# A change to a kernel

A Trainium2 kernel in Tile for eight cores. Each change is traced through the code before it is run; then its result is given, and at the end why.

## The inputs

From the reference program:

~~~python
D_MODEL = 1024
BATCH = 1
SEQ = 512
DEPTH = 2
N_HEADS = 16
HEAD_DIM = D_MODEL // N_HEADS
D_FF = -(-8 * D_MODEL // (3 * 256)) * 256
N_A_LAYERS = DEPTH // 2
N_B_LAYERS = DEPTH - N_A_LAYERS
BLOCK = 128
ROPE_THETA = 10000.0
NORM_EPS = 1e-6
DILATED_BRANCHES = ((128, 1), (512, 4), (2048, 16))
kernel_name = "yoco_stickbreak_dilated_hybrid"
_drawn_inputs = setup_float32
def setup_float32(seed: int = 0) -> dict:
    key = jax.random.key(0)
    ks = jax.random.split(key, 14)
    d, f = D_MODEL, D_FF
    nrm = lambda k, shape, fan: jax.random.normal(k, shape, jnp.float32) * fan ** -0.5
    gain = lambda k, shape: 1.0 + 0.02 * jax.random.normal(k, shape, jnp.float32)
    return {
        "x": jax.random.normal(ks[0], (BATCH, SEQ, d), jnp.float32),
        "norm_mix": gain(ks[1], (DEPTH, d)),
        "w_qkv_a": nrm(ks[2], (N_A_LAYERS, d, 3 * d), d),
        "w_o_a": nrm(ks[3], (N_A_LAYERS, d, d), d),
        "norm_kv": gain(ks[4], (d,)),
        "w_kv": nrm(ks[5], (d, 2 * d), d),
        "w_q_b": nrm(ks[6], (N_B_LAYERS, d, d), d),
        "w_o_b": nrm(ks[7], (N_B_LAYERS, d, d), d),
        "norm_ffn": gain(ks[8], (DEPTH, d)),
        "w_gate": nrm(ks[9], (DEPTH, d, f), d),
        "w_up": nrm(ks[10], (DEPTH, d, f), d),
        "w_down": nrm(ks[11], (DEPTH, f, d), f),
        "norm_final": gain(ks[12], (d,)),
    }
def setup_float32(seed=0):
    import zlib
    import numpy as np
    out = dict(_drawn_inputs(seed))
    spreads = {}
    factors = {'norm_mix': 3.496, 'norm_kv': 8.0, 'norm_ffn': 3.107, 'norm_final': 2.889}
    for name, (base, spread) in spreads.items():
        noise = np.random.default_rng([zlib.crc32(name.encode()), seed]).standard_normal(out[name].shape)
        drawn = base * np.exp(spread * noise) if base else spread * noise
        out[name] = __import__('jax').numpy.asarray(drawn.astype(out[name].dtype))
    for name, factor in factors.items():
        out[name] = (out[name] * factor).astype(out[name].dtype)
    return out
def setup_inputs():
    return {k: jnp.asarray(v).astype(jnp.bfloat16) for k, v in setup_float32(0).items()}
~~~

## The kernel

This version passes the check below.

~~~python
import numpy as np
import concourse.bass as bass
from concourse import mybir
BF = mybir.dt.bfloat16
F16 = mybir.dt.float16
F32 = mybir.dt.float32
AF = mybir.ActivationFunctionType
ALU = mybir.AluOpType
AX = mybir.AxisListType
S, D, FF, P = 512, 1024, 2816, 128
NB = 4
FS = FF // 8
EPS = 1e-6
CORES = ("core_a", "core_b", "hbm")
def input_shard_spec():
    return {
        "x": (None, None, CORES),
        "w_o_a": (None, None, CORES),
        "w_o_b": (None, None, CORES),
        "w_q_b": (None, None, CORES),
        "norm_ffn": (None, CORES),
        "norm_final": (CORES,),
        "w_gate": (None, None, CORES),
        "w_up": (None, None, CORES),
        "w_down": (None, CORES, None),
    }
def _tables():
    i = np.arange(P)
    ident = np.eye(P)
    perm = np.zeros((P, P))
    for m in range(P):
        if m % 64 < 32:
            perm[m + 32, m] = -1.0
        else:
            perm[m - 32, m] = 1.0
    inv = 10000.0 ** (-np.arange(0, 64, 2) / 64.0)
    ang = np.arange(S)[None, :] * inv[i % 32][:, None]
    cos, sin = np.cos(ang), np.sin(ang)
    j = np.arange(S)
    maskr = (j[None, :] <= 127 - i[:, None]).astype(np.float64)
    t16 = np.concatenate([ident, perm, cos, sin, maskr], axis=1).astype(np.float16)
    jj = j % P
    rel = j // P
    d = rel[None, :] * P + i[:, None] - jj[None, :]
    c = ((d >= 0) & (d <= 128)).astype(int) + ((d >= 0) & (d % 4 == 0)) + ((d >= 0) & (d % 16 == 0))
    lnc = np.where(c > 0, 8.0 * np.log(np.maximum(c, 1)), -1e30)
    lnc = np.concatenate([lnc[:, r * P : (r + 1) * P] for r in (3, 2, 1, 0)], axis=1)
    return t16, lnc.astype(np.float32)
def kernel(tc, ins, outs):
    nc = tc.nc
    out = outs[0]
    pid = nc.partition_id()
    t16_np, lnc_np = _tables()
    t16_d = nc.inline_tensor(t16_np, name="tab16")
    lnc_d = nc.inline_tensor(lnc_np, name="tablnc")
    ALL = [list(range(8))]
    with (
        tc.sbuf_pool(name="w", bufs=1) as wp,
        tc.sbuf_pool(name="x", bufs=1) as xp,
        tc.sbuf_pool(name="t", bufs=2) as tp,
        tc.psum_pool(name="mm", bufs=4) as pm,
        tc.psum_pool(name="at", bufs=2) as pa,
    ):
        x_sb = wp.tile([P, NB, P], BF, name="x_sb")
        nc.sync.dma_start(out=x_sb[:], in_=ins["x"][0].rearrange("(b p) f -> p b f", p=P))
        t16 = wp.tile([P, 128 * 2 + 512 * 3], F16, name="t16")
        nc.scalar.dma_start(out=t16[:, 0:256], in_=t16_d[:, 0:256])
        gv = wp.tile([32, P], BF, name="gv")
        nc.vector.memset(gv[:], 0.0)
        nc.scalar.dma_start(out=gv[0:8, :], in_=ins["norm_kv"].rearrange("(k p) -> k p", p=P))
        nc.scalar.dma_start(out=gv[8:16, :], in_=ins["norm_mix"][1].rearrange("(k p) -> k p", p=P))
        nc.sync.dma_start(out=gv[16:17, :], in_=ins["norm_mix"][0:1, bass.ds(pid * P, P)])
        nc.scalar.dma_start(out=gv[17:19, :], in_=ins["norm_ffn"][:, :])
        nc.scalar.dma_start(out=gv[19:20, :], in_=ins["norm_final"].rearrange("(o p) -> o p", o=1))
        wqkv0 = wp.tile([P, 8, 3, P], BF, name="wqkv0")
        wv0 = ins["w_qkv_a"][0].rearrange("(k p) (t f) -> p k t f", p=P, t=3)
        for t in range(3):
            nc.sync.dma_start(out=wqkv0[:, :, t, :], in_=wv0[:, :, t, bass.ds(pid * P, P)])
        nc.scalar.dma_start(out=t16[:, 1280:1792], in_=t16_d[:, 1280:1792])
        wo, wgu, wd = [], [], []
        for l in range(2):
            wo.append(wp.tile([P, 8, P], BF, name=f"wo{l}"))
            wgu.append(wp.tile([P, 2, 8, 3 * P], BF, name=f"wgu{l}"))
            wd.append(wp.tile([P, 3, D], BF, name=f"wd{l}"))
        wqkv1b = wp.tile([P, 8, 3, P], BF, name="wqkv1b")
        wqkv1 = wp.tile([P, 8, 3, P], F16, name="wqkv1")
        lnc = wp.tile([P, 512], F32, name="lnc")
        def load_ffn(l):
            for m, nm in enumerate(("w_gate", "w_up")):
                src = ins[nm][l].rearrange("(k p) f -> p k f", p=P)
                nc.sync.dma_start(out=wgu[l][:, m, :, 0:256], in_=src[:, :, 0:256])
                nc.sync.dma_start(out=wgu[l][:, m, :, 256:384], in_=src[:, :, 224:352])
            dn = ins["w_down"][l]
            nc.gpsimd.memset(wd[l][0:32, 2, :], 0.0)
            nc.sync.dma_start(out=wd[l][:, 0:2, :], in_=dn[0:256, :].rearrange("(j p) f -> p j f", p=P))
            nc.sync.dma_start(out=wd[l][32:128, 2, :], in_=dn[256:352, :])
        nc.sync.dma_start(out=wo[0][:], in_=ins["w_o_a"][0].rearrange("(k p) f -> p k f", p=P))
        load_ffn(0)
        nc.sync.dma_start(out=wqkv1b[:, :, 0, :], in_=ins["w_q_b"][0].rearrange("(k p) f -> p k f", p=P))
        wkv = ins["w_kv"].rearrange("(k p) (t f) -> p k t f", p=P, t=2)
        for t in range(2):
            nc.sync.dma_start(out=wqkv1b[:, :, 1 + t, :], in_=wkv[:, :, t, bass.ds(pid * P, P)])
        nc.sync.dma_start(out=t16[:, 256:1280], in_=t16_d[:, 256:1280])
        nc.sync.dma_start(out=lnc[:], in_=lnc_d[:])
        nc.sync.dma_start(out=wo[1][:], in_=ins["w_o_b"][0].rearrange("(k p) f -> p k f", p=P))
        load_ffn(1)
        ident = t16[:, 0:128]
        perm = t16[:, 128:256]
        cos = t16[:, 256:768]
        sin = t16[:, 768:1280]
        maskr = t16[:, 1280:1792]
        identb = wp.tile([P, P], BF, name="identb")
        nc.vector.tensor_copy(identb[:], ident)
        ones16 = wp.tile([P, P], F16, name="ones16")
        nc.vector.memset(ones16[:], 1.0)
        meanc = wp.tile([P, 1], BF, name="meanc")
        nc.vector.memset(meanc[:], 1.0 / D)
        mhalf = wp.tile([P, 1], F32, name="mhalf")
        nc.vector.memset(mhalf[:], -0.5)
        gps = pa.tile([P, 32], BF, tag="sm", name="gps")
        nc.tensor.transpose(gps[:], gv[:], identb[0:32, 0:32])
        g = wp.tile([P, 32], F32, name="g")
        nc.vector.tensor_copy(g[:], gps[:])
        def scale_w1():
            for k in range(8):
                nc.vector.tensor_scalar(wqkv1[:, k, 0, :], wqkv1b[:, k, 0, :], g[:, 8 + k : 9 + k], None, op0=ALU.mult)
                nc.vector.tensor_scalar(wqkv1[:, k, 1:3, :], wqkv1b[:, k, 1:3, :], g[:, k : k + 1], None, op0=ALU.mult)
        def xt(nm, shape, dt):
            return [xp.tile(shape, dt, name=f"{nm}_{c}") for c in range(NB)]
        hx = [xt(f"hx{i}", [P, 8, P], F16) for i in range(4)]
        st = [xt(f"st{i}", [P, 8, 1], F32) for i in range(5)]
        oall = [xt(f"oa{l}", [P, 8, P], F16) for l in range(2)]
        drv = [xt(f"dr{l}", [P, 8, P], F16) for l in range(2)]
        fin = xt("fin", [P, 8, P], F16)
        h = xt("h", [P, P], F32)
        shared = [t[:] for grp in (*hx, *st, *oall, *drv, fin) for t in grp]
        with tc.collective(replica_groups=ALL, shared_outs=shared, sems=len(shared)) as cc:
            sem_of = {}
            used = [0]
            def xchg(dst, src, **kw):
                s = cc.sems[used[0]]
                used[0] += 1
                inc = cc.remote_dma_broadcast_einops(dst, src, remote_sem=s, **kw)
                cc.wait_inc(s, inc, acquire=[dst])
            def gather(dst, src):
                xchg(dst, src, repeat="R p f -> S p R f")
            def stats(i, c, accum):
                gather(st[i][c][:], accum[:])
                ss = tp.tile([P, 1], F32, name="ss", tag="ss")
                nc.vector.tensor_reduce(ss[:], st[i][c][:].rearrange("p r o -> p (r o)"), axis=AX.X, op=ALU.add)
                rc = tp.tile([P, 1], F32, name="rc", tag="rc", bufs=6)
                nc.gpsimd.tensor_tensor(rc[:], ss[:], mhalf[:], op=ALU.pow)
                return rc
            def rows(rc):
                dg = tp.tile([P, P], F16, name="dg", tag="dg")
                nc.vector.tensor_scalar(dg[:], ident, rc[:, 0:1], None, op0=ALU.mult)
                rp = pa.tile([P, P], F32, name="rp", tag="sm")
                nc.tensor.matmul(rp[:], ones16[:], dg[:], start=True, stop=True)
                rb = tp.tile([P, P], F32, name="rb", tag="rb", bufs=6)
                nc.scalar.activation(rb[:], rp[:], AF.Copy)
                return rb
            def send_norm(i, c, gain):
                hg = tp.tile([P, P], F16, name="hg", tag="hg", bufs=4)
                if gain is None:
                    nc.scalar.activation(hg[:], h[c][:], AF.Copy)
                else:
                    nc.scalar.activation(hg[:], h[c][:], AF.Copy, scale=gain)
                if i < 4:
                    gather(hx[i][c][:], hg[:])
                else:
                    tpz = pa.tile([P, P], F16, name="tpz", tag="sm")
                    nc.tensor.transpose(tpz[:], hg[:], ident)
                    ht = tp.tile([P, P], F16, name="ht", tag="ht")
                    nc.vector.tensor_copy(ht[:], tpz[:])
                    gather(fin[c][:], ht[:])
                sq = tp.tile([P, P], BF, name="sq", tag="sq")
                nc.scalar.activation(sq[:], h[c][:], AF.Square)
                sp = pa.tile([P, 1], F32, name="sp", tag="sm")
                nc.tensor.matmul(sp[:], sq[:], meanc[:], start=True, stop=True)
                sc = tp.tile([P, 1], F32, name="sc", tag="sc")
                nc.vector.tensor_scalar(sc[:], sp[:], EPS / 8, None, op0=ALU.add)
                return stats(i, c, sc)
            qk = [[xp.tile([P, 2, S], F16, name=f"qk{l}")] for l in range(2)]
            vv = [xp.tile([P, NB, P], F16, name=f"v{l}") for l in range(2)]
            def qkv(l, c, rc, rb):
                w = (wqkv0, wqkv1)[l]
                src = hx[0 if l == 0 else 2][c]
                cs = slice(c * P, (c + 1) * P)
                ps = pm.tile([P, 2, P], F32, name="qkp", tag="mm")
                for t in range(2):
                    for k in range(8):
                        nc.tensor.matmul(ps[:, t, :], w[:, k, t, :], src[:, k, :], start=(k == 0), stop=(k == 7))
                pv = pm.tile([P, P], F32, name="vp", tag="mm")
                for k in range(8):
                    nc.tensor.matmul(pv[:], src[:, k, :], w[:, k, 2, :], start=(k == 0), stop=(k == 7))
                rb2 = rb[:].unsqueeze(1).to_broadcast([P, 2, P])
                if l == 0:
                    nc.vector.tensor_tensor(qk[l][0][:, :, cs], ps[:], rb2, op=ALU.mult)
                else:
                    qs = tp.tile([P, 2, P], F16, name="qs", tag="qs")
                    nc.vector.tensor_tensor(qs[:], ps[:], rb2, op=ALU.mult)
                    pr = pm.tile([P, 2, P], F32, name="prot", tag="mm")
                    nc.tensor.matmul(pr[:], perm, qs[:], start=True, stop=True)
                    t1 = tp.tile([P, 2, P], F16, name="t1", tag="t1")
                    nc.vector.tensor_tensor(t1[:], qs[:], cos[:, cs].unsqueeze(1).to_broadcast([P, 2, P]), op=ALU.mult)
                    t2 = tp.tile([P, 2, P], F16, name="t2", tag="t2")
                    nc.vector.tensor_tensor(t2[:], pr[:], sin[:, cs].unsqueeze(1).to_broadcast([P, 2, P]), op=ALU.mult)
                    nc.vector.tensor_tensor(qk[l][0][:, :, cs], t1[:], t2[:], op=ALU.add)
                nc.scalar.activation(vv[l][:, c, :], pv[:], AF.Copy, scale=rc[:, 0:1])
            def attn(l, c):
                N = (c + 1) * P
                q, v = qk[l][0], vv[l]
                op = pa.tile([P, P], F32, name="op", tag="sm")
                for hd in range(2):
                    hs = slice(64 * hd, 64 * hd + 64)
                    z = pa.tile([P, S], F32, name="z", tag="z")
                    nc.tensor.matmul(z[:, 0:N], q[hs, 0, c * P : N], q[hs, 1, 0:N], start=True, stop=True)
                    w = tp.tile([P, S], F16, name="wt", tag="wt")
                    if l == 0:
                        a = tp.tile([P, S], F32, name="a", tag="a")
                        nc.scalar.activation(a[:, 0:N][:, ::-1], z[:, 0:N], AF.Sigmoid, scale=-0.125)
                        sc = tp.tile([P, S + 1], F32, name="scan", tag="scan")
                        nc.gpsimd.memset(sc[:, 0:1], 1.0)
                        nc.vector.tensor_tensor_scan(sc[:, 1 : N + 1], a[:, 0:N], maskr[:, 0:N], 1.0, op0=ALU.mult, op1=ALU.max)
                        nc.vector.tensor_tensor(w[:, 0:N][:, ::-1], sc[:, 0:N], sc[:, 1 : N + 1], op=ALU.subtract)
                    else:
                        a = tp.tile([P, S], F32, name="a", tag="a")
                        m = tp.tile([P, 1], F32, name="m", tag="m")
                        nc.vector.tensor_tensor_reduce(
                            out=a[:, 0:N], in0=z[:, 0:N], in1=lnc[:, S - N : S], scale=-0.125, scalar=3e38,
                            op0=ALU.add, op1=ALU.min, accum_out=m[:],
                        )
                        pe = tp.tile([P, S], F16, name="pe", tag="pe")
                        den = tp.tile([P, 1], F32, name="den", tag="den")
                        nc.scalar.activation(pe[:, 0:N], a[:, 0:N], AF.Exp, bias=m[:], scale=-1.0, accum_out=den[:])
                        rd = tp.tile([P, 1], F32, name="rd", tag="rd")
                        nc.vector.reciprocal(rd[:], den[:])
                        nc.vector.tensor_scalar(w[:, 0:N], pe[:, 0:N], rd[:, 0:1], None, op0=ALU.mult)
                    wtp = pa.tile([P, NB, P], F16, name="wtp", tag="z")
                    for kb in range(c + 1):
                        nc.tensor.transpose(wtp[:, kb, :], w[:, kb * P : (kb + 1) * P], ident)
                    wts = tp.tile([P, NB, P], F16, name="wts", tag="wts")
                    nc.scalar.activation(wts[:, 0 : c + 1, :], wtp[:, 0 : c + 1, :], AF.Copy)
                    for kb in range(c + 1):
                        nc.tensor.matmul(op[hs, :], v[:, kb, hs], wts[:, kb, :], start=(kb == 0), stop=(kb == c))
                o = tp.tile([P, P], F16, name="o", tag="o")
                nc.scalar.activation(o[:], op[:], AF.Copy)
                gather(oall[l][c][:], o[:])
            def proj_o(l, c):
                ps = pm.tile([P, P], F32, name="wop", tag="mm")
                for k in range(8):
                    nc.tensor.matmul(ps[:], wo[l][:, k, :], oall[l][c][:, k, :], start=(k == 0), stop=(k == 7))
                nc.vector.tensor_tensor(h[c][:], ps[:], h[c][:], op=ALU.add)
            def ffn_up(l, c, rb):
                src = hx[1 + 2 * l][c]
                rb3 = rb[:].unsqueeze(1).to_broadcast([P, 3, P])
                pg = pm.tile([P, 3, P], F32, name="pg", tag="mm")
                pu = pm.tile([P, 3, P], F32, name="pu", tag="mm")
                for m, ps in enumerate((pg, pu)):
                    for j in range(3):
                        for k in range(8):
                            nc.tensor.matmul(
                                ps[:, j, :], wgu[l][:, m, k, j * P : (j + 1) * P], src[:, k, :],
                                start=(k == 0), stop=(k == 7),
                            )
                gs = tp.tile([P, 3, P], F16, name="gs", tag="gs")
                nc.vector.tensor_tensor(gs[:], pg[:], rb3, op=ALU.mult)
                th = tp.tile([P, 3, P], F32, name="th", tag="th")
                nc.scalar.activation(th[:], gs[:], AF.Tanh, scale=0.5)
                us = tp.tile([P, 3, P], F16, name="us", tag="us")
                nc.vector.scalar_tensor_tensor(us[:], pu[:], 0.5, rb3, op0=ALU.mult, op1=ALU.mult)
                sl = tp.tile([P, 3, P], F16, name="sl", tag="sl")
                nc.vector.scalar_tensor_tensor(sl[:], th[:], 1.0, gs[:], op0=ALU.add, op1=ALU.mult)
                act = tp.tile([P, 3, P], F16, name="act", tag="act", bufs=4)
                nc.vector.tensor_tensor(act[:], sl[:], us[:], op=ALU.mult)
                return act
            def ffn_down(l, c, act):
                src = xp.tile([P, 8, P], F16, name=f"ds{l}_{c}")
                for half in range(2):
                    ps = pm.tile([P, 4, P], F32, name="pd", tag="mm")
                    for m in range(4):
                        col = (half * 4 + m) * P
                        for j in range(3):
                            nc.tensor.matmul(
                                ps[:, m, :], wd[l][:, j, col : col + P], act[:, j, :], start=(j == 0), stop=(j == 2)
                            )
                    nc.scalar.activation(src[:, half * 4 : half * 4 + 4, :], ps[:], AF.Copy)
                r = drv[l][c]
                xchg(r[:], src[:], rearrange="R p S f -> S p R f")
            def ffn_sum(l, c):
                r = drv[l][c]
                t4 = tp.tile([P, 4, P], F16, name="t4", tag="t4")
                nc.vector.tensor_tensor(t4[:], r[:, 0:4, :], r[:, 4:8, :], op=ALU.add)
                t2 = tp.tile([P, 2, P], F16, name="t2s", tag="t2s")
                nc.vector.tensor_tensor(t2[:], t4[:, 0:2, :], t4[:, 2:4, :], op=ALU.add)
                t1 = tp.tile([P, P], F32, name="t1s", tag="t1s")
                nc.vector.tensor_tensor(t1[:], t2[:, 0, :], t2[:, 1, :], op=ALU.add)
                nc.vector.tensor_tensor(h[c][:], t1[:], h[c][:], op=ALU.add)
            C = range(NB)
            rcs, rbs = {}, {}
            for c in C:
                px = pa.tile([P, P], BF, name="px", tag="sm")
                nc.tensor.transpose(px[:], x_sb[:, c, :], identb[:])
                nc.vector.tensor_copy(h[c][:], px[:])
                rcs[0, c] = send_norm(0, c, g[:, 16:17])
            for l in range(2):
                i = 2 * l
                for c in C:
                    rbs[i, c] = rows(rcs[i, c])
                    qkv(l, c, rcs[i, c], rbs[i, c])
                if l == 0:
                    scale_w1()
                for c in C:
                    attn(l, c)
                for c in C:
                    proj_o(l, c)
                    rcs[i + 1, c] = send_norm(i + 1, c, g[:, 17 + l : 18 + l])
                acts = {}
                for c in C:
                    rbs[i + 1, c] = rows(rcs[i + 1, c])
                    acts[c] = ffn_up(l, c, rbs[i + 1, c])
                for c in C:
                    ffn_down(l, c, acts[c])
                for c in C:
                    ffn_sum(l, c)
                    if l == 0:
                        rcs[2, c] = send_norm(2, c, None)
                    else:
                        rcs[4, c] = send_norm(4, c, g[:, 19:20])
            for c in C:
                ob = tp.tile([P, D], BF, name="ob", tag="ob")
                nc.vector.tensor_scalar(ob[:], fin[c][:].rearrange("p r f -> p (r f)"), rcs[4, c][:, 0:1], None, op0=ALU.mult)
                nc.sync.dma_start(out=out[0][c * P : (c + 1) * P, :], in_=ob[:])
~~~

## The check

Each version is built for the chip and then run in the instruction-level simulator with its race detector on. The run must end, and the outputs must be finite and agree with the reference within bounds. A version can fail by a data race, a semaphore race, a deadlock, NaN or inf, wrong values, a read of memory that it has not written, or a refusal by the build. The simulator fills memory that was never written with NaN and refuses most reads of bytes that still belong to an earlier tile. Tile gives a tile its slot at its first write; tiles of one tag take their slots in the order in which the code first writes them, while other ready work may be reordered; a deadlock over slots is found when the kernel is built.

## Change 1, to the kernel above

~~~diff
--- before.py
+++ after.py
@@ -46,6 +46,13 @@
     lnc = np.where(c > 0, 8.0 * np.log(np.maximum(c, 1)), -1e30)
     lnc = np.concatenate([lnc[:, r * P : (r + 1) * P] for r in (3, 2, 1, 0)], axis=1)
     return t16, lnc.astype(np.float32)
+SCRIPT = """
+x00 x01 x02 x03
+Q00 Q01 Z00 Q02 T00 Z01 V00 Q03 T01 Z02 V01 W00 T02 S10 V02 W01 Z03 S11 G00 W02 T03 S12 V03 G01 W03 S13 D00 G02 D01 G03
+K00 K01 K02 K03 K10 K11 K12 K13 F00 D02 S20 F01 D03 S21 F02
+Q10 R10 F03 S22 Q11 R11 Z10 S23 Q12 R12 T10 Z11 V10 Q13 R13 T11 Z12 V11 W10 T12 S30 V12 W11 Z13 S31 G10 W12 T13 S32 V13 G11 W13 S33
+D10 G12 D11 G13 F10 D12 S40 F11 D13 S41 O00 F12 S42 O01 F13 S43 O02 O03
+"""
 def kernel(tc, ins, outs):
     nc = tc.nc
     out = outs[0]
@@ -54,55 +61,68 @@
     t16_d = nc.inline_tensor(t16_np, name="tab16")
     lnc_d = nc.inline_tensor(lnc_np, name="tablnc")
     ALL = [list(range(8))]
+    E = mybir.EngineType
+    def after(inst, *deps):
+        for d in deps:
+            tc.add_manual_dep(
+                inst.ins, d.ins.name,
+                mybir.DependencyInfo(mybir.DependencyClass.Sync, mybir.DependencyReason.DATA), reason="pace the loads",
+            )
     with (
         tc.sbuf_pool(name="w", bufs=1) as wp,
         tc.sbuf_pool(name="x", bufs=1) as xp,
         tc.sbuf_pool(name="t", bufs=2) as tp,
-        tc.psum_pool(name="mm", bufs=4) as pm,
-        tc.psum_pool(name="at", bufs=2) as pa,
+        tc.psum_pool(name="mm", bufs=3) as pm,
+        tc.psum_pool(name="at", bufs=1) as pa,
     ):
+        t16 = wp.tile([P, 128 * 2 + 512 * 3], F16, name="t16")
         x_sb = wp.tile([P, NB, P], BF, name="x_sb")
         nc.sync.dma_start(out=x_sb[:], in_=ins["x"][0].rearrange("(b p) f -> p b f", p=P))
-        t16 = wp.tile([P, 128 * 2 + 512 * 3], F16, name="t16")
         nc.scalar.dma_start(out=t16[:, 0:256], in_=t16_d[:, 0:256])
         gv = wp.tile([32, P], BF, name="gv")
         nc.vector.memset(gv[:], 0.0)
-        nc.scalar.dma_start(out=gv[0:8, :], in_=ins["norm_kv"].rearrange("(k p) -> k p", p=P))
-        nc.scalar.dma_start(out=gv[8:16, :], in_=ins["norm_mix"][1].rearrange("(k p) -> k p", p=P))
         nc.sync.dma_start(out=gv[16:17, :], in_=ins["norm_mix"][0:1, bass.ds(pid * P, P)])
         nc.scalar.dma_start(out=gv[17:19, :], in_=ins["norm_ffn"][:, :])
         nc.scalar.dma_start(out=gv[19:20, :], in_=ins["norm_final"].rearrange("(o p) -> o p", o=1))
+        nc.scalar.dma_start(out=gv[0:8, :], in_=ins["norm_kv"].rearrange("(k p) -> k p", p=P))
+        nc.scalar.dma_start(out=gv[8:16, :], in_=ins["norm_mix"][1].rearrange("(k p) -> k p", p=P))
         wqkv0 = wp.tile([P, 8, 3, P], BF, name="wqkv0")
-        wv0 = ins["w_qkv_a"][0].rearrange("(k p) (t f) -> p k t f", p=P, t=3)
-        for t in range(3):
-            nc.sync.dma_start(out=wqkv0[:, :, t, :], in_=wv0[:, :, t, bass.ds(pid * P, P)])
-        nc.scalar.dma_start(out=t16[:, 1280:1792], in_=t16_d[:, 1280:1792])
-        wo, wgu, wd = [], [], []
-        for l in range(2):
-            wo.append(wp.tile([P, 8, P], BF, name=f"wo{l}"))
-            wgu.append(wp.tile([P, 2, 8, 3 * P], BF, name=f"wgu{l}"))
-            wd.append(wp.tile([P, 3, D], BF, name=f"wd{l}"))
+        wo = [wp.tile([P, 8, P], BF, name=f"wo{l}") for l in range(2)]
+        wgu = [wp.tile([P, 2, 8, FS], BF, name=f"wgu{l}") for l in range(2)]
+        wd = [wp.tile([P, 3, D], BF, name=f"wd{l}") for l in range(2)]
         wqkv1b = wp.tile([P, 8, 3, P], BF, name="wqkv1b")
         wqkv1 = wp.tile([P, 8, 3, P], F16, name="wqkv1")
         lnc = wp.tile([P, 512], F32, name="lnc")
+        paced = []
+        def load(dst, src, depth=2):
+            d = nc.sync.dma_start(out=dst, in_=src)
+            if depth and len(paced) >= depth:
+                after(d, paced[-depth])
+            paced.append(d)
+        def rows_of(ap):
+            return ap.rearrange("(k p) f -> p k f", p=P)
         def load_ffn(l):
             for m, nm in enumerate(("w_gate", "w_up")):
-                src = ins[nm][l].rearrange("(k p) f -> p k f", p=P)
-                nc.sync.dma_start(out=wgu[l][:, m, :, 0:256], in_=src[:, :, 0:256])
-                nc.sync.dma_start(out=wgu[l][:, m, :, 256:384], in_=src[:, :, 224:352])
+                src = rows_of(ins[nm][l])
+                for q in range(2):
+                    load(wgu[l][:, m, 4 * q : 4 * q + 4, :], src[:, 4 * q : 4 * q + 4, :])
             dn = ins["w_down"][l]
             nc.gpsimd.memset(wd[l][0:32, 2, :], 0.0)
-            nc.sync.dma_start(out=wd[l][:, 0:2, :], in_=dn[0:256, :].rearrange("(j p) f -> p j f", p=P))
-            nc.sync.dma_start(out=wd[l][32:128, 2, :], in_=dn[256:352, :])
-        nc.sync.dma_start(out=wo[0][:], in_=ins["w_o_a"][0].rearrange("(k p) f -> p k f", p=P))
+            load(wd[l][:, 0:2, :], rows_of(dn[0:256, :]))
+            load(wd[l][32:128, 2, :], dn[256:352, :])
+        wv0 = ins["w_qkv_a"][0].rearrange("(k p) (t f) -> p k t f", p=P, t=3)
+        for t in range(3):
+            load(wqkv0[:, :, t, :], wv0[:, :, t, bass.ds(pid * P, P)], 0)
+        nc.scalar.dma_start(out=t16[:, 1280:1792], in_=t16_d[:, 1280:1792])
+        load(wo[0][:], rows_of(ins["w_o_a"][0]))
         load_ffn(0)
-        nc.sync.dma_start(out=wqkv1b[:, :, 0, :], in_=ins["w_q_b"][0].rearrange("(k p) f -> p k f", p=P))
+        load(wqkv1b[:, :, 0, :], rows_of(ins["w_q_b"][0]))
         wkv = ins["w_kv"].rearrange("(k p) (t f) -> p k t f", p=P, t=2)
         for t in range(2):
-            nc.sync.dma_start(out=wqkv1b[:, :, 1 + t, :], in_=wkv[:, :, t, bass.ds(pid * P, P)])
-        nc.sync.dma_start(out=t16[:, 256:1280], in_=t16_d[:, 256:1280])
-        nc.sync.dma_start(out=lnc[:], in_=lnc_d[:])
-        nc.sync.dma_start(out=wo[1][:], in_=ins["w_o_b"][0].rearrange("(k p) f -> p k f", p=P))
+            load(wqkv1b[:, :, 1 + t, :], wkv[:, :, t, bass.ds(pid * P, P)])
+        load(t16[:, 256:1280], t16_d[:, 256:1280])
+        load(lnc[:], lnc_d[:])
+        load(wo[1][:], rows_of(ins["w_o_b"][0]))
         load_ffn(1)
         ident = t16[:, 0:128]
         perm = t16[:, 128:256]
@@ -117,14 +137,17 @@
         nc.vector.memset(meanc[:], 1.0 / D)
         mhalf = wp.tile([P, 1], F32, name="mhalf")
         nc.vector.memset(mhalf[:], -0.5)
-        gps = pa.tile([P, 32], BF, tag="sm", name="gps")
-        nc.tensor.transpose(gps[:], gv[:], identb[0:32, 0:32])
+        scan = [wp.tile([P, S + 1], F32, name=f"scan{i}") for i in range(3)]
+        for t in scan:
+            nc.vector.memset(t[:, 0:1], 1.0)
         g = wp.tile([P, 32], F32, name="g")
-        nc.vector.tensor_copy(g[:], gps[:])
-        def scale_w1():
-            for k in range(8):
-                nc.vector.tensor_scalar(wqkv1[:, k, 0, :], wqkv1b[:, k, 0, :], g[:, 8 + k : 9 + k], None, op0=ALU.mult)
-                nc.vector.tensor_scalar(wqkv1[:, k, 1:3, :], wqkv1b[:, k, 1:3, :], g[:, k : k + 1], None, op0=ALU.mult)
+        def gains():
+            gps = pa.tile([P, 32], BF, tag="sm", name="gps")
+            nc.tensor.transpose(gps[:], gv[:], identb[0:32, 0:32])
+            nc.vector.tensor_copy(g[:], gps[:])
+        def scale_w1(k):
+            nc.vector.tensor_scalar(wqkv1[:, k, 0, :], wqkv1b[:, k, 0, :], g[:, 8 + k : 9 + k], None, op0=ALU.mult)
+            nc.vector.tensor_scalar(wqkv1[:, k, 1:3, :], wqkv1b[:, k, 1:3, :], g[:, k : k + 1], None, op0=ALU.mult)
         def xt(nm, shape, dt):
             return [xp.tile(shape, dt, name=f"{nm}_{c}") for c in range(NB)]
         hx = [xt(f"hx{i}", [P, 8, P], F16) for i in range(4)]
@@ -133,9 +156,11 @@
         drv = [xt(f"dr{l}", [P, 8, P], F16) for l in range(2)]
         fin = xt("fin", [P, 8, P], F16)
         h = xt("h", [P, P], F32)
+        qk = [xp.tile([P, 2, S], F16, name=f"qk{l}") for l in range(2)]
+        vv = [xp.tile([P, NB, P], F16, name=f"v{l}") for l in range(2)]
         shared = [t[:] for grp in (*hx, *st, *oall, *drv, fin) for t in grp]
+        rcs, rbs, ws, acts, sqs, ops, wtss = {}, {}, {}, {}, {}, {}, {}
         with tc.collective(replica_groups=ALL, shared_outs=shared, sems=len(shared)) as cc:
-            sem_of = {}
             used = [0]
             def xchg(dst, src, **kw):
                 s = cc.sems[used[0]]
@@ -144,22 +169,36 @@
                 cc.wait_inc(s, inc, acquire=[dst])
             def gather(dst, src):
                 xchg(dst, src, repeat="R p f -> S p R f")
-            def stats(i, c, accum):
-                gather(st[i][c][:], accum[:])
+            def stats(i, c, part):
+                gather(st[i][c][:], part[:])
                 ss = tp.tile([P, 1], F32, name="ss", tag="ss")
                 nc.vector.tensor_reduce(ss[:], st[i][c][:].rearrange("p r o -> p (r o)"), axis=AX.X, op=ALU.add)
                 rc = tp.tile([P, 1], F32, name="rc", tag="rc", bufs=6)
                 nc.gpsimd.tensor_tensor(rc[:], ss[:], mhalf[:], op=ALU.pow)
-                return rc
-            def rows(rc):
+                rcs[i, c] = rc
+            def rows(i, c):
                 dg = tp.tile([P, P], F16, name="dg", tag="dg")
-                nc.vector.tensor_scalar(dg[:], ident, rc[:, 0:1], None, op0=ALU.mult)
+                nc.vector.tensor_scalar(dg[:], ident, rcs[i, c][:, 0:1], None, op0=ALU.mult)
                 rp = pa.tile([P, P], F32, name="rp", tag="sm")
                 nc.tensor.matmul(rp[:], ones16[:], dg[:], start=True, stop=True)
-                rb = tp.tile([P, P], F32, name="rb", tag="rb", bufs=6)
+                rb = tp.tile([P, P], F32, name="rb", tag="rb", bufs=4)
                 nc.scalar.activation(rb[:], rp[:], AF.Copy)
-                return rb
-            def send_norm(i, c, gain):
+                rbs[i, c] = rb
+            def XIN(c):
+                px = pa.tile([P, P], BF, name="px", tag="sm")
+                nc.tensor.transpose(px[:], x_sb[:, c, :], identb[:])
+                hg = tp.tile([P, P], F16, name="hg", tag="hg", bufs=4)
+                nc.scalar.activation(hg[:], px[:], AF.Copy, scale=g[:, 16:17])
+                gather(hx[0][c][:], hg[:])
+                nc.vector.tensor_copy(h[c][:], px[:])
+                jk = tp.tile([P, P], F32, name="jk", tag="jk")
+                sc = tp.tile([P, 1], F32, name="sc", tag="sc")
+                nc.vector.tensor_tensor_reduce(
+                    out=jk[:], in0=x_sb[:, c, :], in1=x_sb[:, c, :], scale=1.0 / D, scalar=EPS / 8,
+                    op0=ALU.mult, op1=ALU.add, accum_out=sc[:],
+                )
+                stats(0, c, sc)
+            def send(i, c, gain):
                 hg = tp.tile([P, P], F16, name="hg", tag="hg", bufs=4)
                 if gain is None:
                     nc.scalar.activation(hg[:], h[c][:], AF.Copy)
@@ -167,64 +206,76 @@
                     nc.scalar.activation(hg[:], h[c][:], AF.Copy, scale=gain)
                 if i < 4:
                     gather(hx[i][c][:], hg[:])
-                else:
+                sq = tp.tile([P, P], BF, name="sq", tag="sq")
+                nc.scalar.activation(sq[:], h[c][:], AF.Square)
+                sqs[i, c] = sq, hg
+            def SP(i, c):
+                sq, hg = sqs[i, c]
+                if i == 4:
                     tpz = pa.tile([P, P], F16, name="tpz", tag="sm")
                     nc.tensor.transpose(tpz[:], hg[:], ident)
                     ht = tp.tile([P, P], F16, name="ht", tag="ht")
                     nc.vector.tensor_copy(ht[:], tpz[:])
                     gather(fin[c][:], ht[:])
-                sq = tp.tile([P, P], BF, name="sq", tag="sq")
-                nc.scalar.activation(sq[:], h[c][:], AF.Square)
                 sp = pa.tile([P, 1], F32, name="sp", tag="sm")
                 nc.tensor.matmul(sp[:], sq[:], meanc[:], start=True, stop=True)
                 sc = tp.tile([P, 1], F32, name="sc", tag="sc")
                 nc.vector.tensor_scalar(sc[:], sp[:], EPS / 8, None, op0=ALU.add)
-                return stats(i, c, sc)
-            qk = [[xp.tile([P, 2, S], F16, name=f"qk{l}")] for l in range(2)]
-            vv = [xp.tile([P, NB, P], F16, name=f"v{l}") for l in range(2)]
-            def qkv(l, c, rc, rb):
+                stats(i, c, sc)
+            def Q(l, c):
                 w = (wqkv0, wqkv1)[l]
-                src = hx[0 if l == 0 else 2][c]
+                i = 2 * l
+                src = hx[i][c]
                 cs = slice(c * P, (c + 1) * P)
-                ps = pm.tile([P, 2, P], F32, name="qkp", tag="mm")
+                ps = pm.tile([P, 3, P], F32, name="qkp", tag="mm")
                 for t in range(2):
                     for k in range(8):
                         nc.tensor.matmul(ps[:, t, :], w[:, k, t, :], src[:, k, :], start=(k == 0), stop=(k == 7))
-                pv = pm.tile([P, P], F32, name="vp", tag="mm")
                 for k in range(8):
-                    nc.tensor.matmul(pv[:], src[:, k, :], w[:, k, 2, :], start=(k == 0), stop=(k == 7))
-                rb2 = rb[:].unsqueeze(1).to_broadcast([P, 2, P])
+                    nc.tensor.matmul(ps[:, 2, :], src[:, k, :], w[:, k, 2, :], start=(k == 0), stop=(k == 7))
+                rows(i, c)
+                rb2 = rbs[i, c][:].unsqueeze(1).to_broadcast([P, 2, P])
                 if l == 0:
-                    nc.vector.tensor_tensor(qk[l][0][:, :, cs], ps[:], rb2, op=ALU.mult)
+                    nc.vector.tensor_tensor(qk[l][:, :, cs], ps[:, 0:2, :], rb2, op=ALU.mult)
                 else:
                     qs = tp.tile([P, 2, P], F16, name="qs", tag="qs")
-                    nc.vector.tensor_tensor(qs[:], ps[:], rb2, op=ALU.mult)
-                    pr = pm.tile([P, 2, P], F32, name="prot", tag="mm")
-                    nc.tensor.matmul(pr[:], perm, qs[:], start=True, stop=True)
-                    t1 = tp.tile([P, 2, P], F16, name="t1", tag="t1")
-                    nc.vector.tensor_tensor(t1[:], qs[:], cos[:, cs].unsqueeze(1).to_broadcast([P, 2, P]), op=ALU.mult)
-                    t2 = tp.tile([P, 2, P], F16, name="t2", tag="t2")
-                    nc.vector.tensor_tensor(t2[:], pr[:], sin[:, cs].unsqueeze(1).to_broadcast([P, 2, P]), op=ALU.mult)
-                    nc.vector.tensor_tensor(qk[l][0][:, :, cs], t1[:], t2[:], op=ALU.add)
-                nc.scalar.activation(vv[l][:, c, :], pv[:], AF.Copy, scale=rc[:, 0:1])
-            def attn(l, c):
+                    nc.vector.tensor_tensor(qs[:], ps[:, 0:2, :], rb2, op=ALU.mult)
+                    qs_[c] = qs
+                nc.scalar.activation(vv[l][:, c, :], ps[:, 2, :], AF.Copy, scale=rcs[i, c][:, 0:1])
+            qs_ = {}
+            def ROT(l, c):
+                if l == 0:
+                    return
+                cs = slice(c * P, (c + 1) * P)
+                qs = qs_[c]
+                pr = pa.tile([P, 2, P], F32, name="prot", tag="sm")
+                nc.tensor.matmul(pr[:], perm, qs[:], start=True, stop=True)
+                t1 = tp.tile([P, 2, P], F16, name="t1", tag="t1")
+                nc.vector.tensor_tensor(t1[:], qs[:], cos[:, cs].unsqueeze(1).to_broadcast([P, 2, P]), op=ALU.mult)
+                t2 = tp.tile([P, 2, P], F16, name="t2", tag="t2")
+                nc.vector.tensor_tensor(t2[:], pr[:], sin[:, cs].unsqueeze(1).to_broadcast([P, 2, P]), op=ALU.mult)
+                nc.vector.tensor_tensor(qk[l][:, :, cs], t1[:], t2[:], op=ALU.add)
+            nscan = [0]
+            def Z(l, c):
                 N = (c + 1) * P
-                q, v = qk[l][0], vv[l]
-                op = pa.tile([P, P], F32, name="op", tag="sm")
+                q = qk[l]
+                zs = []
                 for hd in range(2):
                     hs = slice(64 * hd, 64 * hd + 64)
-                    z = pa.tile([P, S], F32, name="z", tag="z")
+                    z = pa.tile([P, S], F32, name="z", tag="z", bufs=2)
                     nc.tensor.matmul(z[:, 0:N], q[hs, 0, c * P : N], q[hs, 1, 0:N], start=True, stop=True)
-                    w = tp.tile([P, S], F16, name="wt", tag="wt")
+                    zs.append(z)
+                for hd in range(2):
+                    z = zs[hd]
+                    w = tp.tile([P, S], F16, name="wt", tag="wt", bufs=4)
+                    a = tp.tile([P, S], F32, name="a", tag="a")
                     if l == 0:
-                        a = tp.tile([P, S], F32, name="a", tag="a")
                         nc.scalar.activation(a[:, 0:N][:, ::-1], z[:, 0:N], AF.Sigmoid, scale=-0.125)
-                        sc = tp.tile([P, S + 1], F32, name="scan", tag="scan")
-                        nc.gpsimd.memset(sc[:, 0:1], 1.0)
+                        sc = scan[nscan[0] % 3]
+                        nscan[0] += 1
                         nc.vector.tensor_tensor_scan(sc[:, 1 : N + 1], a[:, 0:N], maskr[:, 0:N], 1.0, op0=ALU.mult, op1=ALU.max)
                         nc.vector.tensor_tensor(w[:, 0:N][:, ::-1], sc[:, 0:N], sc[:, 1 : N + 1], op=ALU.subtract)
                     else:
-                        a = tp.tile([P, S], F32, name="a", tag="a")
                         m = tp.tile([P, 1], F32, name="m", tag="m")
                         nc.vector.tensor_tensor_reduce(
                             out=a[:, 0:N], in0=z[:, 0:N], in1=lnc[:, S - N : S], scale=-0.125, scalar=3e38,
@@ -236,33 +287,47 @@
                         rd = tp.tile([P, 1], F32, name="rd", tag="rd")
                         nc.vector.reciprocal(rd[:], den[:])
                         nc.vector.tensor_scalar(w[:, 0:N], pe[:, 0:N], rd[:, 0:1], None, op0=ALU.mult)
-                    wtp = pa.tile([P, NB, P], F16, name="wtp", tag="z")
+                    ws[l, c, hd] = w
+            def T(l, c):
+                wtp = pa.tile([P, 2, NB, P], F16, name="wtp", tag="wtp")
+                wts = tp.tile([P, 2, NB, P], F16, name="wts", tag="wts")
+                for hd in range(2):
                     for kb in range(c + 1):
-                        nc.tensor.transpose(wtp[:, kb, :], w[:, kb * P : (kb + 1) * P], ident)
-                    wts = tp.tile([P, NB, P], F16, name="wts", tag="wts")
-                    nc.scalar.activation(wts[:, 0 : c + 1, :], wtp[:, 0 : c + 1, :], AF.Copy)
+                        nc.tensor.transpose(wtp[:, hd, kb, :], ws[l, c, hd][:, kb * P : (kb + 1) * P], ident)
+                nc.scalar.activation(wts[:, :, 0 : c + 1, :], wtp[:, :, 0 : c + 1, :], AF.Copy)
+                wtss[l, c] = wts
+            def V(l, c):
+                wts = wtss[l, c]
+                op = pa.tile([P, P], F32, name="op", tag="op")
+                for hd in range(2):
+                    hs = slice(64 * hd, 64 * hd + 64)
                     for kb in range(c + 1):
-                        nc.tensor.matmul(op[hs, :], v[:, kb, hs], wts[:, kb, :], start=(kb == 0), stop=(kb == c))
+                        nc.tensor.matmul(op[hs, :], vv[l][:, kb, hs], wts[:, hd, kb, :], start=(kb == 0), stop=(kb == c))
                 o = tp.tile([P, P], F16, name="o", tag="o")
                 nc.scalar.activation(o[:], op[:], AF.Copy)
                 gather(oall[l][c][:], o[:])
-            def proj_o(l, c):
+            def W(l, c):
                 ps = pm.tile([P, P], F32, name="wop", tag="mm")
                 for k in range(8):
                     nc.tensor.matmul(ps[:], wo[l][:, k, :], oall[l][c][:, k, :], start=(k == 0), stop=(k == 7))
                 nc.vector.tensor_tensor(h[c][:], ps[:], h[c][:], op=ALU.add)
-            def ffn_up(l, c, rb):
-                src = hx[1 + 2 * l][c]
-                rb3 = rb[:].unsqueeze(1).to_broadcast([P, 3, P])
+                send(2 * l + 1, c, g[:, 17 + l : 18 + l])
+            cols = (0, 128, 224)
+            def G(l, c):
+                i = 2 * l + 1
+                src = hx[i][c]
                 pg = pm.tile([P, 3, P], F32, name="pg", tag="mm")
                 pu = pm.tile([P, 3, P], F32, name="pu", tag="mm")
                 for m, ps in enumerate((pg, pu)):
                     for j in range(3):
                         for k in range(8):
                             nc.tensor.matmul(
-                                ps[:, j, :], wgu[l][:, m, k, j * P : (j + 1) * P], src[:, k, :],
+                                ps[:, j, :], wgu[l][:, m, k, cols[j] : cols[j] + P], src[:, k, :],
                                 start=(k == 0), stop=(k == 7),
                             )
+                    if m == 0:
+                        rows(i, c)
+                rb3 = rbs[i, c][:].unsqueeze(1).to_broadcast([P, 3, P])
                 gs = tp.tile([P, 3, P], F16, name="gs", tag="gs")
                 nc.vector.tensor_tensor(gs[:], pg[:], rb3, op=ALU.mult)
                 th = tp.tile([P, 3, P], F32, name="th", tag="th")
@@ -273,8 +338,9 @@
                 nc.vector.scalar_tensor_tensor(sl[:], th[:], 1.0, gs[:], op0=ALU.add, op1=ALU.mult)
                 act = tp.tile([P, 3, P], F16, name="act", tag="act", bufs=4)
                 nc.vector.tensor_tensor(act[:], sl[:], us[:], op=ALU.mult)
-                return act
-            def ffn_down(l, c, act):
+                acts[l, c] = act
+            def Dn(l, c):
+                act = acts[l, c]
                 src = xp.tile([P, 8, P], F16, name=f"ds{l}_{c}")
                 for half in range(2):
                     ps = pm.tile([P, 4, P], F32, name="pd", tag="mm")
@@ -287,7 +353,7 @@
                     nc.scalar.activation(src[:, half * 4 : half * 4 + 4, :], ps[:], AF.Copy)
                 r = drv[l][c]
                 xchg(r[:], src[:], rearrange="R p S f -> S p R f")
-            def ffn_sum(l, c):
+            def F(l, c):
                 r = drv[l][c]
                 t4 = tp.tile([P, 4, P], F16, name="t4", tag="t4")
                 nc.vector.tensor_tensor(t4[:], r[:, 0:4, :], r[:, 4:8, :], op=ALU.add)
@@ -296,38 +362,24 @@
                 t1 = tp.tile([P, P], F32, name="t1s", tag="t1s")
                 nc.vector.tensor_tensor(t1[:], t2[:, 0, :], t2[:, 1, :], op=ALU.add)
                 nc.vector.tensor_tensor(h[c][:], t1[:], h[c][:], op=ALU.add)
-            C = range(NB)
-            rcs, rbs = {}, {}
-            for c in C:
-                px = pa.tile([P, P], BF, name="px", tag="sm")
-                nc.tensor.transpose(px[:], x_sb[:, c, :], identb[:])
-                nc.vector.tensor_copy(h[c][:], px[:])
-                rcs[0, c] = send_norm(0, c, g[:, 16:17])
-            for l in range(2):
-                i = 2 * l
-                for c in C:
-                    rbs[i, c] = rows(rcs[i, c])
-                    qkv(l, c, rcs[i, c], rbs[i, c])
-                if l == 0:
-                    scale_w1()
-                for c in C:
-                    attn(l, c)
-                for c in C:
-                    proj_o(l, c)
-                    rcs[i + 1, c] = send_norm(i + 1, c, g[:, 17 + l : 18 + l])
-                acts = {}
-                for c in C:
-                    rbs[i + 1, c] = rows(rcs[i + 1, c])
-                    acts[c] = ffn_up(l, c, rbs[i + 1, c])
-                for c in C:
-                    ffn_down(l, c, acts[c])
-                for c in C:
-                    ffn_sum(l, c)
-                    if l == 0:
-                        rcs[2, c] = send_norm(2, c, None)
-                    else:
-                        rcs[4, c] = send_norm(4, c, g[:, 19:20])
-            for c in C:
+                send(2 if l == 0 else 4, c, None if l == 0 else g[:, 19:20])
+            def OUT(c):
                 ob = tp.tile([P, D], BF, name="ob", tag="ob")
                 nc.vector.tensor_scalar(ob[:], fin[c][:].rearrange("p r f -> p (r f)"), rcs[4, c][:, 0:1], None, op0=ALU.mult)
                 nc.sync.dma_start(out=out[0][c * P : (c + 1) * P, :], in_=ob[:])
+            def run(script):
+                for tok in script.split():
+                    nm, l, c = tok[:-2], int(tok[-2]), int(tok[-1])
+                    if nm == "x":
+                        XIN(c)
+                    elif nm == "S":
+                        SP(l, c)
+                    elif nm == "K":
+                        scale_w1(l * 4 + c)
+                    elif nm == "O":
+                        OUT(c)
+                    else:
+                        dict(Q=Q, R=ROT, Z=Z, T=T, V=V, W=W, G=G, D=Dn, F=F)[nm](l, c)
+            with tc.manual_schedule(engines={E.PE}):
+                gains()
+                run(SCRIPT)
~~~

### Trace

1. The diff in order.
   - `SCRIPT`: a token order.
   - `after`: a Sync edge between load DMAs.
   - PSUM pools: `mm` goes from 4 to 3, `at` from 2 to 1, with `z` at `bufs=2` and new tags `wtp` and `op`.
   - Loads: `wgu` becomes `[P, 2, 8, FS]`, and `load` paces the sync DMAs.
   - `scan` becomes three fixed tiles.
   - `gains()` and `scale_w1(k)` become per-call.
   - `qk` and `vv` move above the collective.
   - `rb` goes from 6 to 4.
   - `XIN` computes the square sum with `tensor_tensor_reduce`.
   - `send`/`SP` are split, with `sqs` holding `sq, hg`.
   - Q merges V into one `[P, 3, P]` tile, and `ROT` is split out.
   - Z, T and V split attention. `wt` goes to 4, and `wts` and `wtp` hold both heads.
   - G uses `cols`.
   - The driver runs under `manual_schedule` for PE.

2. PSUM banks: `mm` 3, `sm` 1, `z` 2, `wtp` 1, `op` 1, which is 8 of 8. Widest tiles: `wtp` is 2·4·128·2 = 2048 bytes, `pd` 2048, `z` 2048, `qkp` 1536. Each fits one bank.

3. Does the token order ask for a result before it is produced?
   - First trips: Q00, Q01, Z00, then T00, V00. Z00 needs only block 0. Z01 follows Q01, Z02 follows Q03, and Z03 follows V02 and W01.
   - Middle: V00 precedes W00, W00 precedes S10, S10 precedes G00, and G00 precedes D00. D00 precedes F00, F00 precedes S20, and S20 precedes Q10.
   - F03 follows D03 and precedes S23, which precedes Q13. K00..K13 give k = 0..7, all before Q10. R10 and R11 precede Z10 and Z11.
   - Last: D13 precedes F13, then S43, then O03.
   - Every core runs the same order, and in it each gather comes before its consumer. No cycle is found.

4. Slots: does a tile outlive the reuse of its slot in code order?
   - `sq` (2): F02 and F03 are both live before S22. F03 takes F01's slot, and S21 has already read that.
   - `rc` (6): allocation 16 (S40) reuses 10, which is (2,2), last read in Q12. Allocations 16–19 survive to OUT with nothing after.
   - `act` (4): G10 reuses `act` of (0,0), read by D00.
   - `wt` (4): each Z writes two and T reads them before the second next Z. `wts` (2): V precedes the second next T.
   - `sm` (1): `gps`, `px`, `rp`, `prot`, `tpz` and `sp` are each read before the next write in code.
   - `mm` (3): G holds `pg` and `pu`. `rp` is issued between them, so `gs` can release `pg`.
   - `hg` (4): S40 transposes F10's copy while only F11 is next.
   Code order is a valid order with all releases, so a slot deadlock is not visible.

5. Does merging V into `ps` lose a partial sum? The groups t = 0, t = 1 and V run one after another, each finished with `stop`. The Trainium skill's PSUM page says `first_mm` clears written bits, not data, so finished columns stay. DVE reads `ps[:, 0:2, :]` while ACT reads `ps[:, 2, :]` in the same bank. That collides on the chip if unordered, but Tile orders same-bank accesses of two engines within one tensor. The same holds for `px`, read by ACT and DVE.

6. `op[hs, :]`: heads write partitions 0–63 and 64–127, which are different quadrants, so the second `start` leaves the first alone. In Z, the K = 64 row tiles at 0 and 64 write two separate `z` slots, hence separate banks. No row-tile clash.

7. `XIN` square sum: `x_sb[p, c, f]` has tokens on partitions, so `scale=1.0 / D` with `op1=ALU.add` from `EPS / 8` gives one value per token. The old matmul with `meanc` gave the same [P, 1] value. The layer-1 call, with scale −0.125 and initial 3e38 under min, uses the same reading of `scale` and `scalar`. Eight cores sum to mean plus EPS. Accumulation is F32 and both inputs start in one quadrant.

8. FFN columns: `cols = (0, 128, 224)` on 352 columns gives a last block of 224..351. `wd` j = 2 has rows 0–31 zeroed and rows 32–127 from `dn[256:352]`, so the overlap 224..255 counts once. Each q loads `src[:, 4q:4q+4, :]`, filling all eight k.

9. `scan[i][:, 0:1]` is set to 1.0 once. The scan writes columns 1..N, so column 0 survives. Reuse after three heads is ordered by tracked accesses. T reads only `0 : c + 1` of both heads, all of it written.

10. Semaphores: 16 `hx`, 20 `st`, 8 `oall`, 8 `drv` and 4 `fin` make 56. The exchanges run 16 + 20 + 8 + 8 + 4 = 56, each with its own semaphore and destination.

11. Pacing: `after(d, paced[-depth])` names an earlier DMA from the same issuer. An earlier DMA needs nothing from a later one, so the intended direction closes no ring. The first three have depth 0.

12. SBUF, in bytes per partition, small tiles rounded to 32.
    - `w`: 3584 + 1024 + 256 + 6144 + 4096 + 22528 + 12288 + 6144 + 6144 + 2048 + 512 + 64 + 6240 + 128 = 71200.
    - `x`: 32768 + 640 + 16384 + 16384 + 8192 + 2048 + 4096 + 2048 + 16384 = 98944.
    - `t`: 43008, led by `wt`, `a`, `wts` and `ob` at 4096 each.
    - Sum: 213152. The SBUF page gives about 208 KiB usable, 212992 if exact. Without rounding the sum is about 212562.
    The old version sums to about 209024. The new total straddles the figure: 160 over rounded, about 430 under unrounded. The exact limit and how small tiles are rounded are not printed, so this stays open.

13. Weighing: order, slots, banks, values and counts all close. The riskiest new access is `wtp` and `ps` shared by both heads or two engines in one bank. Whole-group ordering and Tile's same-bank tracking close it. The one fault left possible is a space refusal at build. The forecast leans to a pass, with H as the alternative.

Verdict before the run: it passes the check (chance of passing: 66 in 100).

### Result

The version was refused by the build.

~~~text
ValueError: Not enough space for pool "t" with 42 kb per partition, max_allocated=0 in MemoryType.SB. There was 41.6875 kb per partition left
Pool allocated at kernel.py:89
~~~

## Trying a fix

Step 12 leaves this open. The message settles it: pool `t` needs 42 KiB, 43008 bytes, its exact sum, and 42688 remain, 320 short. The change's new `jk` tag adds 1024 bytes for an output nobody reads; one buffer returns 512 without changing any value that `XIN` computes or sends.

~~~diff
--- before.py
+++ after.py
@@ -192,5 +192,5 @@
                 gather(hx[0][c][:], hg[:])
                 nc.vector.tensor_copy(h[c][:], px[:])
-                jk = tp.tile([P, P], F32, name="jk", tag="jk")
+                jk = tp.tile([P, P], F32, name="jk", tag="jk", bufs=1)
                 sc = tp.tile([P, 1], F32, name="sc", tag="sc")
                 nc.vector.tensor_tensor_reduce(
~~~

Pool `t` falls to 42496 bytes against 42688 left, so 192 bytes remain. The four `jk` writes all come from the Vector engine in code order and nothing reads them, so the single slot closes no ring of waits. The refusal hid everything after allocation: the direction of the pacing edges and the fixed order of the matmuls are still untested, but their traced order shows no cycle. Chance of passing: 85 in 100.

The patched version passed the check.

The run confirms that 512 bytes from `jk` make pool `t` fit, and that the order, slots and pacing edges behind the refusal pass the check; the patched version was not run on a chip. The patch cures the fault. It gives up only the second `jk` buffer, whose writes all come from the Vector engine anyway. Two BF buffers of `jk` would save as much, untested.

## Why change 1 failed

The rule is a build limit: the pools `w`, `x` and `t` must fit together in each partition, at their padded sizes. The SBUF page of the Trainium skill gives about 208 KiB as the room.

The kernel before the change padded to 209024 bytes and had 3808 to spare; the change adds 4128. `w` grows by 4192, since three fixed `scan` tiles add 6240 and `wgu` at `FS` gives back 2048. `t` shrinks by 64: `wt` and `wts` add 2048 each and `jk` 1024, while the rotating `scan` leaves with 4160 and `rb` drops by 1024. So `jk` is one part of the growth, and not the largest; it is a part that can shrink without changing any value.

On a chip. The build refuses this version, so no program exists and nothing reaches a chip.

The trace in hindsight. Step 12 formed the padded total, 213152 bytes, and then left it open: "The exact limit and how small tiles are rounded are not printed". The language's rule pads SBUF tiles to 32 bytes on each of 128 partitions, and the step had already used it, so the unrounded 212562 was no real alternative. Against 208 KiB taken exactly, 212992, the total was already 160 over. The true room proved another 160 smaller, and nothing printed names those bytes.

The page says "≈208 KiB", so the exact room was not provable to the byte. It was still the better reading, yet step 13 called it "possible" and leaned to a pass.

The patched version differs by one buffer of `jk` and passes, which bears out the conclusions of steps 3 to 11 on order, slots, banks, values and counts.

To carry over. When a change adds SBUF bytes to a kernel already near the limit, add every SBUF pool that is open at the same time in padded bytes, and forecast a refusal for a total above 208 KiB. A total just below that figure stays open: the room here was 212832 bytes.
